# A change to a kernel

A Trainium2 kernel in Tile. Each change is traced through the code before it is run; then its result is given, and at the end why.

## The inputs

From the reference program:

~~~python
D_MODEL = 1024
BATCH = 1
SEQ = 512
DEPTH = 1
POOL_WINDOWS = (2, 4, 8, 16)
N_POOL_GROUPS = len(POOL_WINDOWS)
POOL_WIDTH = D_MODEL // 2
POOL_GROUP = POOL_WIDTH // N_POOL_GROUPS
N_HEADS = 4
HEAD_DIM = D_MODEL // 16
V_HEAD_DIM = 2 * HEAD_DIM
QK_WIDTH = N_HEADS * 2 * HEAD_DIM
ATTN_WIDTH = N_HEADS * V_HEAD_DIM
Q_BLOCK = 128
OFF_POOL = 0
OFF_Q = OFF_POOL + POOL_WIDTH
OFF_K = OFF_Q + QK_WIDTH
OFF_V = OFF_K + QK_WIDTH
OFF_GP = OFF_V + ATTN_WIDTH
OFF_GA = OFF_GP + D_MODEL
IN_WIDTH = OFF_GA + D_MODEL
N_GROUPS = 4
EXPERTS_PER_GROUP = 8
N_EXPERTS = N_GROUPS * EXPERTS_PER_GROUP
TOP_K = 2
D_EXPERT = D_MODEL // 2
ROW_BLOCK = 512
EPS = 1e-6
kernel_name = "hybrid_pool_diffattn_hmoe_block"
_drawn_inputs = setup_inputs
def setup_inputs(seed: int = 0) -> dict:
    key = jax.random.key(seed)
    ks = jax.random.split(key, 24)
    f32 = jnp.float32
    nrm = lambda k, shape, fan: jax.random.normal(k, shape, f32) * (fan ** -0.5)
    gain = lambda k, shape: 1.0 + 0.02 * jax.random.normal(k, shape, f32)
    L = DEPTH
    return {
        "x": jax.random.normal(ks[0], (BATCH, SEQ, D_MODEL), f32),
        "norm1_g": gain(ks[1], (L, D_MODEL)),
        "w_in": nrm(ks[2], (L, D_MODEL, IN_WIDTH), D_MODEL),
        "pool_w": nrm(ks[3], (L, N_POOL_GROUPS, POOL_GROUP, POOL_GROUP), POOL_GROUP),
        "pool_scale": gain(ks[4], (L, POOL_WIDTH)),
        "w_pool_up": nrm(ks[5], (L, POOL_WIDTH, D_MODEL), POOL_WIDTH),
        "q_norm_g": gain(ks[6], (L, HEAD_DIM)),
        "k_norm_g": gain(ks[7], (L, HEAD_DIM)),
        "lambda_q1": 0.1 * jax.random.normal(ks[8], (L, HEAD_DIM), f32),
        "lambda_k1": 0.1 * jax.random.normal(ks[9], (L, HEAD_DIM), f32),
        "lambda_q2": 0.1 * jax.random.normal(ks[10], (L, HEAD_DIM), f32),
        "lambda_k2": 0.1 * jax.random.normal(ks[11], (L, HEAD_DIM), f32),
        "subln_g": gain(ks[12], (L, V_HEAD_DIM)),
        "w_attn_up": nrm(ks[13], (L, ATTN_WIDTH, D_MODEL), ATTN_WIDTH),
        "w_out": nrm(ks[14], (L, D_MODEL, D_MODEL), D_MODEL),
        "norm2_g": gain(ks[15], (L, D_MODEL)),
        "w_router_group": nrm(ks[16], (L, D_MODEL, N_GROUPS), D_MODEL),
        "b_router_group": 0.01 * jax.random.normal(ks[17], (L, N_GROUPS), f32),
        "w_router_expert": nrm(ks[18], (L, D_MODEL, N_EXPERTS), D_MODEL),
        "b_router_expert": 0.01 * jax.random.normal(ks[19], (L, N_EXPERTS), f32),
        "w_expert_gate": nrm(ks[20], (L, N_EXPERTS, D_MODEL, D_EXPERT), D_MODEL),
        "w_expert_up": nrm(ks[21], (L, N_EXPERTS, D_MODEL, D_EXPERT), D_MODEL),
        "w_expert_down": nrm(ks[22], (L, N_EXPERTS, D_EXPERT, D_MODEL), D_EXPERT),
    }
def setup_inputs(seed=0):
    import zlib
    import numpy as np
    out = dict(_drawn_inputs(seed))
    spreads = {}
    factors = {'pool_scale': 11.037,
     'q_norm_g': 3.502,
     'k_norm_g': 5.683,
     'lambda_k1': 8.0,
     'lambda_q2': 8.0,
     'subln_g': 11.306,
     'b_router_group': 20.548,
     'b_router_expert': 16.386,
     'norm2_g': 4.089}
    for name, (base, spread) in spreads.items():
        noise = np.random.default_rng([zlib.crc32(name.encode()), seed]).standard_normal(out[name].shape)
        drawn = base * np.exp(spread * noise) if base else spread * noise
        out[name] = __import__('jax').numpy.asarray(drawn.astype(out[name].dtype))
    for name, factor in factors.items():
        out[name] = (out[name] * factor).astype(out[name].dtype)
    return out
~~~

## The kernel

This version passes the check below. Parts that the changes do not touch are left out, as marked.

~~~python
import math
from contextlib import ExitStack
import concourse.bass as bass
import concourse.tile as tile
from concourse import mybir
from concourse.bass import ds
from concourse._compat import with_exitstack
F32 = mybir.dt.float32
F32R = mybir.dt.float32r
BF16 = mybir.dt.bfloat16
F16 = mybir.dt.float16
I32 = mybir.dt.int32
U32 = mybir.dt.uint32
AF = mybir.ActivationFunctionType
OP = mybir.AluOpType
AX = mybir.AxisListType
ET = mybir.EngineType
SEQ, D = 512, 1024
NT, ND = SEQ // 128, D // 128
H, HD = 4, 64
POOL_W = (2, 4, 8, 16)
OFF_POOL, OFF_Q, OFF_K, OFF_V, OFF_GP, OFF_GA = 0, 512, 1024, 1536, 2048, 3072
NG, EPG, NE = 4, 8, 32
DE = 512
CAP = 64
NOV = 16
EPS = 1e-6
LAM_INIT = 0.8 - 0.6 * math.exp(-0.3 * 0)
NEG = -1.0e30
HN_SCALE = 2.0 ** 10
W_SCALE = 2.0 ** 14
NBIG = 23
NSM = 6
WARM = 12
LEAD = 6
OUT_ORDER = ((0, 0), (1, 0), (0, 1), (2, 0), (1, 1), (3, 0), (2, 1), (3, 1))
STG = 2
PF = (6, 4, 3, 5)
P_OVER = 6
HOLD = 2
@with_exitstack
def hybrid_block_kernel(
    ctx: ExitStack,
    tc: tile.TileContext,
    x: bass.AP,
    norm1_g: bass.AP,
    w_in: bass.AP,
    pool_w: bass.AP,
    pool_scale: bass.AP,
    w_pool_up: bass.AP,
    q_norm_g: bass.AP,
    k_norm_g: bass.AP,
    lambda_q1: bass.AP,
    lambda_k1: bass.AP,
    lambda_q2: bass.AP,
    lambda_k2: bass.AP,
# ... lines 57 to 68 left out
):
# ... lines 70 to 74 left out
    const = ctx.enter_context(tc.tile_pool(name="const", bufs=1))
    tiny = ctx.enter_context(tc.tile_pool(name="tiny", bufs=3))
    big = ctx.enter_context(tc.tile_pool(name="big", bufs=NBIG))
    sm = ctx.enter_context(tc.tile_pool(name="sm", bufs=NSM))
    psum = ctx.enter_context(tc.tile_pool(name="psum", bufs=8, space=bass.MemoryType.PSUM))
    ctx.enter_context(tc.manual_schedule())
    names = iter(range(10 ** 6))
    def S(shape, dt=F32, name="s"):
        return big.tile(shape, dt, tag="S", name=f"{name}{next(names)}")
    def T(name="t"):
        return sm.tile([128, 512], F32, tag="T", name=f"{name}{next(names)}")
    def T_half(name):
        return sm.tile([128, 1024], F16, tag="T", name=f"{name}{next(names)}")
    def bank(name="b", shape=(128, 512)):
        return psum.tile(list(shape), F32, tag="B", name=f"{name}{next(names)}")
    def small(shape, tag, dt=F32, bufs=3):
        return tiny.tile(shape, dt, tag=tag, name=f"{tag}{next(names)}", bufs=bufs)
    mm = nc.tensor.matmul
    tt = nc.vector.tensor_tensor
    ts = nc.vector.tensor_scalar
    stt = nc.vector.scalar_tensor_tensor
    def f(ap):
        return ap.bitcast(F32)
    xt = [S([128, 2, D], name="x") for _ in range(2)]
    def x_tile(t):
        return xt[t // 2][:, t % 2, :]
    def load_x(t):
        nc.sync.dma_start(x_tile(t), x_rows[t * 128:(t + 1) * 128, :])
    def bcast(ap, n):
        return bass.AP(tensor=ap.tensor, offset=ap.offset, ap=[[0, 128], [1, n]])
    pieces = []
    for c0 in (OFF_Q, OFF_K, OFF_V, OFF_POOL, OFF_GP, OFF_GP + 512, OFF_GA):
        pieces += [(w_in, 0, c0), (w_in, 4, c0)]
    pieces += [(w_pool_up, 0, 0), (w_pool_up, 0, 512), (w_attn_up, 0, 0)]
    pieces += [(w_in, 0, OFF_GA + 512), (w_in, 4, OFF_GA + 512), (w_attn_up, 0, 512)]
    N_GEMM = len(pieces)
# ... lines 111 to 113 left out
    def stage_to(n):
        while n_loaded[0] < min(n, len(pieces)):
            i = n_loaded[0]
            w, k0, c0 = pieces[i]
            st = S([128, 4, 512], name="w")
            nc.sync.dma_start(st, w[k0 * 128:(k0 + 4) * 128, c0:c0 + 512].rearrange("(k p) c -> p k c", p=128))
            staged[i] = st
            n_loaded[0] += 1
    def split_to(n):
        while n_split[0] < min(n, 4 * len(pieces)):
            i, c = divmod(n_split[0], 4)
            if c == 0:
                stage_to(i + 1)
                ready[i] = (S([128, 4, 512], F32R, name="wh"), S([128, 4, 512], F32R, name="wl"))
            src, hi, lo = staged[i][:, c, :], ready[i][0][:, c, :], ready[i][1][:, c, :]
            if pieces[i][0] is w_in:
                g = g1c[:, pieces[i][1] + c:pieces[i][1] + c + 1]
                nc.scalar.mul(hi, src, g)
                stt(lo, src, g, f(hi), op0=OP.mult, op1=OP.subtract)
            else:
                nc.scalar.copy(hi, src)
                tt(lo, src, f(hi), op=OP.subtract)
            if c == 3:
                del staged[i]
                stage_to(i + STG)
            n_split[0] += 1
    g1c = const.tile([128, ND], F32, name="g1c")
    load_x(0)
    load_x(1)
    nc.sync.dma_start(g1c, bass.AP(tensor=norm1_g.tensor, offset=norm1_g.offset, ap=[[1, 128], [128, ND]]))
    stage_to(1)
    for t in range(2, NT):
        load_x(t)
    stage_to(2)
    jp = const.tile([128, 128], F32, name="jp")
    nc.gpsimd.iota(jp, pattern=[[1, 128]], base=0, channel_multiplier=-1, allow_small_or_imprecise_dtypes=True)
    ident = const.tile([128, 128], F32, name="ident")
    ts(ident, jp, 0.0, None, op0=OP.is_equal)
    ident_h = const.tile([128, 128], F16, name="ident_h")
    mhalf = const.tile([128, 8], F32, name="mhalf")
    nc.gpsimd.memset(mhalf, -0.5)
    def rsqrt(r, ms):
        nc.gpsimd.tensor_tensor(r, ms, mhalf[:, :ms.shape[-1]], op=OP.pow)
    qk_g = const.tile([128, 2], F32, name="qk_g")
    lam_v = T("lam_v")[:, :4 * HD].rearrange("p (i d) -> p i d", i=4)
    cols = const.tile([128, 8], F32, name="cols")
    wgrp = T("wgrp")[:, :512].rearrange("p (g d) -> p g d", g=4)
    wr = const.tile([128, ND, NG + NE], F32, name="wr")
    br = const.tile([128, NG + NE], F32, name="br")
    for i, g in enumerate((q_norm_g, k_norm_g)):
        for m in range(2):
            nc.sync.dma_start(qk_g[m * 64:(m + 1) * 64, i:i + 1],
                              bass.AP(tensor=g.tensor, offset=g.offset, ap=[[1, 64], [1, 1]]))
    stage_to(4)
    for i, v in enumerate((lambda_q1, lambda_k1, lambda_q2, lambda_k2)):
        nc.sync.dma_start(lam_v[:, i, :], bcast(v, HD))
    nc.sync.dma_start(cols[:, 0:4], bass.AP(tensor=pool_scale.tensor, offset=pool_scale.offset,
# ... lines 171 to 175 left out
    g2c = const.tile([128, ND], F32, name="g2c")
    g2p = const.tile([128, ND], F32, name="g2p")
# ... lines 178 to 182 left out
    rc = const.tile([128, 16], F32, name="rc")
    neglam = const.tile([128, 1], F32, name="neglam")
    dist = T("dist")[:, :SEQ]
    nc.gpsimd.iota(dist, pattern=[[-1, SEQ]], base=SEQ - 128, channel_multiplier=1,
                   allow_small_or_imprecise_dtypes=True)
    nc.gpsimd.affine_select(dist, dist, pattern=[[-1, SEQ]], base=SEQ - 128, channel_multiplier=1,
                            compare_op=OP.is_ge, fill=-NEG)
    nc.gpsimd.iota(rc, pattern=[[1, 16]], base=1, channel_multiplier=0, allow_small_or_imprecise_dtypes=True)
    def late_consts():
# ... lines 192 to 200 left out
        lsum = const.tile([128, 2], F32, name="lsum")
# ... lines 202 to 208 left out
    rst = const.tile([128, NT], F32, name="rst")
    def h_norm(t):
        xn = S([128, 2, D], name="xn")
        ss = small([128, 1], "ss")
        nc.scalar.activation(xn[:, 1, :], x_tile(t), AF.Square, accum_out=ss)
        ms = small([128, 1], "ms")
        ts(ms, ss, 1.0 / D, EPS, op0=OP.mult, op1=OP.add)
        rsqrt(rst[:, t:t + 1], ms)
        nc.vector.tensor_scalar(xn[:, 0, :], x_tile(t), rst[:, t:t + 1], None, op0=OP.mult)
        return xn
    def h_transpose(t, xn):
        for half in range(2):
            p = bank("tx", (128, 4, 128))
            for j in range(4):
                c = half * 4 + j
                nc.tensor.transpose(p[:, j, :], xn[:, 0, c * 128:(c + 1) * 128], ident)
            hi, lo = hT[half]
            s = slice(t * 128, (t + 1) * 128)
            nc.scalar.copy(hi[:, :, s], p)
            tt(lo[:, :, s], p, f(hi[:, :, s]), op=OP.subtract)
    def tok_unit(b, i, kh, t, src, first, last, mid=None):
        whi, wlo = ready[i]
        ahi, alo = src[kh]
        s = slice(t * 128, (t + 1) * 128)
        for k in range(4):
            mm(b, ahi[:, k, s], whi[:, k, :], start=first and k == 0, stop=False)
            mm(b, ahi[:, k, s], wlo[:, k, :], start=False, stop=False)
            mm(b, alo[:, k, s], whi[:, k, :], start=False, stop=last and k == 3)
            if k == 1 and mid:
                mid()
    def ch_unit(b, i, blk, src, first, last):
        whi, wlo = ready[i]
        ahi, alo = src
        s = slice(blk * 128, (blk + 1) * 128)
        for k in range(4):
            mm(b, whi[:, k, s], ahi[:, k, :], start=first and k == 0, stop=False)
            mm(b, whi[:, k, s], alo[:, k, :], start=False, stop=False)
            mm(b, wlo[:, k, s], ahi[:, k, :], start=False, stop=last and k == 3)
    qkT = {}
    def qk_norm(b):
# ... lines 249 to 259 left out
        return qs
    def qk_transpose(qs, which, t):
        p = bank("tq", (128, 4, 128))
        for h in range(H):
            nc.tensor.transpose(p[:, h, :], qs[:, h * 128:(h + 1) * 128], ident)
        if t == 0:
            qkT[which] = S([128, H, SEQ], name="qkT")
        dst = qkT[which]
        nc.scalar.mul(dst[:, :, t * 128:(t + 1) * 128], p, qk_g[:, which:which + 1])
    oT = []
    def attention():
        st = {}
# ... lines 272 to 294 left out
        def combine(c):
            i, h = divmod(c, H)
            n = (i + 1) * 128
            ssum = st["s", i]
            p0, p1 = st.pop(("p", c))
            r = small([128, 1], "r1")
            nc.vector.reciprocal(r, ssum[:, h, 1:2])
            cf = small([128, 1], "cf")
            stt(cf, r, neglam, ssum[:, h, 0:1], op0=OP.mult, op1=OP.mult)
            stt(p0[:, :n], p1[:, :n], cf, p0[:, :n], op0=OP.mult, op1=OP.add)
            st["a", c] = p0
        def transpose_a(c):
            i, h = divmod(c, H)
            a = st.pop(("a", c))
            b = bank("ta", (128, 4, 128))
            for j in range(i + 1):
                nc.tensor.transpose(b[:, j, :], a[:, j * 128:(j + 1) * 128], ident)
            aT = T("aT")
            nc.scalar.copy(aT[:, :(i + 1) * 128], b[:, :i + 1, :].rearrange("p a b -> p (a b)"))
            st["aT", c] = aT
        def av(c):
            i, h = divmod(c, H)
            if h == 0:
                st["o", i] = bank("o", (128, H, 128))
            aT = st.pop(("aT", c))
            for j in range(i + 1):
                mm(st["o", i][:, h, :], aT[:, j * 128:(j + 1) * 128], vv[:, j, h * 128:(h + 1) * 128],
                   start=j == 0, stop=j == i)
# ... lines 323 to 338 left out
        def o_transpose(i):
            if i == 0:
                oT.extend((S([128, H, SEQ], F32R, name="oTh"), S([128, H, SEQ], F32R, name="oTl")))
            on = st.pop(("on", i))
            b = bank("to", (128, H, 128))
            for h in range(H):
                nc.tensor.transpose(b[:, h, :], on[:, h * 128:(h + 1) * 128], ident)
            s = slice(i * 128, (i + 1) * 128)
            nc.scalar.mul(oT[0][:, :, s], b, cols[:, 4:5])
            stt(oT[1][:, :, s], b, cols[:, 4:5], f(oT[0][:, :, s]), op0=OP.mult, op1=OP.subtract)
# ... lines 349 to 364 left out
    def pool_group(g, b):
        w = POOL_W[g]
        PAD = 16
# ... lines 368 to 391 left out
    def tick():
        unit_no[0] += 1
        u = unit_no[0]
        split_to(u + LEAD + max(0, u - 4 * N_GEMM))
        due = [x for x in tasks if x[0] <= u]
        for x in due:
            tasks.remove(x)
        for x in due:
            x[1]()
    def after(n, fn):
        tasks.append((unit_no[0] + n, fn))
# ... lines 403 to 421 left out
    split_to(8)
    def qk_done(b, which, t):
        qs = qk_norm(b)
        after(4, lambda: qk_transpose(qs, which, t))
    for t in range(NT):
        tok_unit(bq[t], 1, 1, t, hT, False, True)
        qk_done(bq[t], 0, t)
        tick()
    bk = [bank("k") for _ in range(NT)]
    for kh in range(2):
        for t in range(NT):
# ... lines 433 to 437 left out
    def att_step():
        for _ in att:
            after(2, att_step)
            break
    after(5, att_step)
    vv = S([128, NT, SEQ], name="v")
    bv = [bank("v") for _ in range(NT)]
    for kh in range(2):
        for t in range(NT):
# ... lines 447 to 450 left out
    def ch_group(i0, src2, evac):
        bs = [bank("g") for _ in range(4)]
        for kh in range(len(src2)):
            i = i0 + kh
            for blk in range(4):
                ch_unit(bs[blk], i, blk, src2[kh], kh == 0, kh == len(src2) - 1)
                if kh == len(src2) - 1:
                    evac(blk, bs[blk])
                tick()
    def evac_u(g, b):
        gen = pool_group(g, b)
        next(gen)
        after(2, lambda: next(gen))
        after(4, lambda: next(gen))
    ch_group(6, hT, evac_u)
    gate_raw = {}
    def evac_gate(n):
        gate_raw[n] = S([128, 4, SEQ], name="gate")
        def go(blk, b):
            nc.scalar.copy(gate_raw[n][:, blk, :], b)
        return go
    ch_group(8, hT, evac_gate(0))
    ch_group(10, hT, evac_gate(1))
    ch_group(12, hT, evac_gate(2))
    def sigmoid(n):
        for blk in range(4):
            nc.scalar.activation(gate_raw[n][:, blk, :], gate_raw[n][:, blk, :], AF.Sigmoid)
    merged = {}
    def evac_pool(n):
        def go(blk, b):
            tt(gate_raw[n][:, blk, :], b, gate_raw[n][:, blk, :], op=OP.mult)
        return go
    def evac_attn(n):
        def go(blk, b):
            if blk == 0:
                merged[n] = (S([128, 4, SEQ], F32R, name="mh"), S([128, 4, SEQ], F32R, name="ml"))
            m = T("m")[:, :SEQ]
            tt(m, b, gate_raw[2 + n][:, blk, :], op=OP.mult)
            tt(m, m, gate_raw[n][:, blk, :], op=OP.add)
            hi, lo = merged[n]
            nc.scalar.copy(hi[:, blk, :], m)
            tt(lo[:, blk, :], m, f(hi[:, blk, :]), op=OP.subtract)
        return go
    sigmoid(0)
    ch_group(14, [yT], evac_pool(0))
    sigmoid(1)
    ch_group(15, [yT], evac_pool(1))
    for _ in att:
        pass
    sigmoid(2)
    ch_group(16, [oT], evac_attn(0))
    gate_raw[3] = S([128, 4, SEQ], name="gate")
    def evac_ga1(blk, b):
        nc.scalar.activation(gate_raw[3][:, blk, :], b, AF.Sigmoid)
    ch_group(17, hT, evac_ga1)
    stage_to(len(pieces))
    acc = [S([128, 2, D], name="acc") for _ in range(2)]
    def acc_t(t):
        return acc[t // 2][:, t % 2, :]
    for t in range(2):
        nc.sync.dma_start(acc[t], x_rows[t * 256:(t + 1) * 256, :].rearrange("(t p) d -> p t d", p=128))
# ... lines 512 to 514 left out
    for e in range(0, NE, 2):
        for w in "guq" if e == NE - 2 else "gud":
            for part in range(4 if w == "q" else 2):
                for par in range(2):
                    order.append((w, e + par, part))
    e_next = [0]
    def expert_ap(w, e, half):
        e = ds(e, 1) if isinstance(e, int) else e
        if w == "q":
            return w_down[e].rearrange("e (p j) n -> p (e j) n", j=4)[:, :, 256 * half:256 * (half + 1)]
        if w == "d":
            return w_down[e].rearrange("e (p j) n -> p (e j) n", j=4)[:, 2 * half:2 * half + 2, :]
        src = w_gate if w == "g" else w_up
        return src[e].rearrange("e (p j) n -> p (e j) n", j=8)[:, 4 * half:4 * half + 4, :]
    def prefetch(n):
        for _ in range(n):
            if e_next[0] < len(order):
                key = order[e_next[0]]
                e_next[0] += 1
                st = S({"d": [128, 2, 1024], "q": [128, 4, 256]}.get(key[0], [128, 4, 512]), name="e")
                nc.sync.dma_start(st, expert_ap(*key))
                ew[key] = st
    hn = []
    iota_g = const.tile([128, NG], F32, name="iota_g")
    nc.gpsimd.iota(iota_g, pattern=[[-1, NG]], base=NG, channel_multiplier=0, allow_small_or_imprecise_dtypes=True)
    iota_u = const.tile([128, NE], F32, name="iota_u")
    nc.gpsimd.iota(iota_u, pattern=[[1, NE]], base=0, channel_multiplier=0, allow_small_or_imprecise_dtypes=True)
    slot1 = const.tile([128, CAP], F32, name="slot1")
    nc.gpsimd.iota(slot1, pattern=[[1, CAP]], base=1, channel_multiplier=0, allow_small_or_imprecise_dtypes=True)
    ones_b = const.tile([128, 128], BF16, name="ones_b")
    nc.gpsimd.memset(ones_b, 1.0)
    tri = const.tile([128, 128], BF16, name="tri")
    ts(tri, jp, 0.0, None, op0=OP.is_gt)
    A_b = const.tile([128, NT, NE], BF16, name="A_b")
    R1 = const.tile([128, NT, NE], F32, name="R1")
    Wst = const.tile([128, NT, NE, 2], F16, name="Wst")
    sel = {}
    first = {}
    def x2_half(t, hf, b):
        a = acc_t(t)[:, hf * 512:(hf + 1) * 512]
        tt(a, b, a, op=OP.add)
        if hf == 0:
            sel[t] = {"ss": small([128, 2], "ss2", bufs=4)}
        nc.scalar.activation(T("sq2")[:, :512], a, AF.Square, accum_out=sel[t]["ss"][:, hf:hf + 1])
    def x2_rstd(t):
        ss = sel[t]["ss"]
        ms = small([128, 1], "ms")
        tt(ms, ss[:, 0:1], ss[:, 1:2], op=OP.add)
        ts(ms, ms, HN_SCALE ** -2 / D, HN_SCALE ** -2 * EPS, op0=OP.mult, op1=OP.add)
        sel[t]["r"] = small([128, 1], "r2", bufs=4)
        rsqrt(sel[t]["r"], ms)
    def hn_split(t):
        hn_hi(t)
        hn_lo(t, 0, ND)
    def hn_parts(t):
        return (z[:, t] for z in hn)
    def x2_cols(t):
        return acc_t(t).rearrange("p (q j) -> p j q", j=ND)
    def hn_hi(t):
        if t == 0:
            hn.extend(S([128, NT, ND, 128], F16, name="hn") for _ in range(2))
        hi, _ = hn_parts(t)
        nc.scalar.mul(hi, x2_cols(t), sel[t]["r"])
    def hn_lo(t, j0, j1):
        hi, lo = hn_parts(t)
        stt(lo[:, j0:j1], x2_cols(t)[:, j0:j1], sel[t]["r"], hi[:, j0:j1], op0=OP.mult, op1=OP.subtract)
    def rt_transpose(t, hf):
        sel[t]["T", hf] = T("xgT")[:, :512].rearrange("p (j q) -> p j q", j=4)
        p = bank("th", (128, 4, 128))
        for j in range(4):
            c = hf * 4 + j
            nc.tensor.transpose(p[:, j, :], acc_t(t)[:, c * 128:(c + 1) * 128], ident)
        nc.scalar.copy(sel[t]["T", hf], p)
    def rt_logits(t, *halves):
        if t in (0, NT - 1) and 0 in halves:
            first["lg", t] = bank("lg", (128, NT, 128))
        q = sel[t]
        q["lg"] = first["lg", NT - 1 if t == NT - 1 else 0][:, t]
        for hf in halves:
            for j in range(4 * hf, 4 * hf + 4):
                mm(q["lg"][:, :NG + NE], q["T", hf][:, j % 4, :], wr[:, j, :], start=j == 0, stop=j == ND - 1)
    def select_ops(t):
        q = sel[t]
        lg = small([128, NG + NE], "lg", bufs=4)
        stt(lg, q["lg"][:, :NG + NE], q["r"], br, op0=OP.mult, op1=OP.add)
        yield
        mg = small([128, 1], "mg", bufs=4)
        nc.vector.tensor_reduce(mg, lg[:, :NG], axis=AX.X, op=OP.max)
        yield
        cand = small([128, NG], "cand")
        best = small([128, 1], "best")
        stt(cand, lg[:, :NG], mg, iota_g, op0=OP.is_equal, op1=OP.mult)
        yield
        nc.vector.tensor_reduce(best, cand, axis=AX.X, op=OP.max)
        yield
        pen = small([128, NG], "pen")
        ts(pen, iota_g, best, NEG, op0=OP.not_equal, op1=OP.mult)
        yield
        le = small([128, NG, EPG], "le", bufs=4)
        tt(le, lg[:, NG:].rearrange("p (g e) -> p g e", e=EPG), pen[:, :, None].to_broadcast([128, NG, EPG]),
           op=OP.add)
        yield
        le = le.rearrange("p g e -> p (g e)")
        top = small([128, 8], "top", bufs=4)
        nc.vector.max(top, le)
        yield
        idx = small([128, 8], "idx", U32)
        nc.vector.max_index(idx, top, le)
        yield
        idf = small([128, 2], "idf", bufs=4)
        nc.vector.tensor_copy(idf, idx[:, 0:2])
        yield
        o1 = small([128, NE], "o1", bufs=4)
        ts(o1, iota_u, idf[:, 0:1], None, op0=OP.is_equal)
        yield
        stt(A_b[:, t, :], iota_u, idf[:, 1:2], o1, op0=OP.is_equal, op1=OP.add)
        yield
        q["v"] = (lg, le, mg, top, idf, o1)
    def rt_select(*tiles):
        gens = [select_ops(t) for t in tiles]
        while gens:
            for g in list(gens):
                try:
                    next(g)
                except StopIteration:
                    gens.remove(g)
    def rt_rank(t):
        rk = sel[t]["lg"][:, 64:64 + NE]
        for s in range(t):
            mm(rk, ones_b, A_b[:, s, :], start=s == 0, stop=False)
        mm(rk, tri, A_b[:, t, :], start=t == 0, stop=True)
        stt(R1[:, t, :], rk, 1.0, A_b[:, t, :], op0=OP.add, op1=OP.mult)
    def rt_weights(t):
        lg, le, mg, top, idf, o1 = sel[t]["v"]
        nm = small([128, 2], "nm")
        ts(nm[:, 0:1], mg, -1.0, None, op0=OP.mult)
        ts(nm[:, 1:2], top[:, 0:1], -1.0, None, op0=OP.mult)
        ex = small([128, NG + NE], "ex")
        sums = small([128, 2], "sums")
# ... lines 654 to 660 left out
        ps = small([128, 1], "ps")
        ts(pp, pv, rs[:, 1:2], None, op0=OP.mult)
        tt(ps, pp[:, 0:1], pp[:, 1:2], op=OP.add)
        rp = small([128, 1], "rp")
        nc.vector.reciprocal(rp, ps)
        ts(pp, pp, rs[:, 0:1], rp, op0=OP.mult, op1=OP.mult)
        wt = small([128, NE], "wt")
        ts(wt, o1, pp[:, 0:1], W_SCALE, op0=OP.mult, op1=OP.mult)
        o2 = small([128, NE], "o2")
        ts(o2, iota_u, idf[:, 1:2], pp[:, 1:2], op0=OP.is_equal, op1=OP.mult)
        stt(wt, o2, W_SCALE, wt, op0=OP.mult, op1=OP.add)
        nc.vector.tensor_copy(Wst[:, t, :, 0], wt)
        tt(Wst[:, t, :, 1], wt, Wst[:, t, :, 0], op=OP.subtract)
    def ranked(t):
        rt_rank(t)
        prep_P(0, t, t + 1, first)
    def gather_first(t, ks=(0, 1)):
        gather(P_of(first), 4 * CAP, t, t + 1, first, ks)
    def out_proj():
        i = N_GEMM
        bs = [bank("wo") for _ in range(NT)]
        prefetch(PF[0])
        for kq in range(2):
            for t in range(NT):
                tok_unit(bs[t], i + kq, kq, t, merged, kq == 0, kq == 1)
                if kq == 1:
                    x2_half(t, 0, bs[t])
                    after(2, lambda t=t: rt_transpose(t, 0))
                tick()
        prefetch(PF[1])
        last = NT - 1
        bs = {}
        mid = None
        for n, (t, kq) in enumerate(OUT_ORDER):
            if kq == 0:
                bs[t] = bank("wo")
            tok_unit(bs[t], i + 2 + kq, kq, t, merged, kq == 0, kq == 1, mid)
            mid = None
            if kq == 1:
                x2_half(t, 1, bs[t])
                x2_rstd(t)
                if t < last:
                    mid = lambda t=t: rt_transpose(t, 1)
                    after(1, lambda t=t: hn_split(t))
                    after(2, lambda t=t: rt_logits(t, 0, 1))
                    after(2, lambda t=t: rt_select(t))
                if t < last - 1:
                    after(3, lambda t=t: ranked(t))
            if n == 6:
                rt_logits(last, 0)
            tick()
        prefetch(PF[2])
        assert not tasks, tasks
        gather_first(0, (0,))
# ... lines 715 to 718 left out
        ranked(last - 1)
        gather_first(1)
        gather_first(last - 1, (0,))
        rt_select(last)
        rt_rank(last)
        gather_first(last - 1, (1,))
        prep_P(0, last, last + 1, first)
        hn_lo(last, 0, 4)
        hn_lo(last, 4, 8)
        prefetch(PF[3])
        gather_first(last)
        groups[0] = first
        for t in range(NT):
            rt_weights(t)
    def make_P(P, col, sl):
        ne, n_slot = P.shape[1:]
        tt(P, sl[:, None, :].to_broadcast([128, ne, n_slot]), col[:, :, None].to_broadcast([128, ne, n_slot]),
           op=OP.is_equal)
    def gather(P, n, t0, t1, st, ks=(0, 1)):
        per = 512 // n
        if t0 == 0 and 0 in ks:
            st["b"] = [bank("xg", (128, per, n)) for _ in range(ND // per)]
            st["x"] = S([128, ND, n], name="xT") if ND * n > 512 else \
                T("xT")[:, :ND * n].rearrange("p (j s) -> p j s", j=ND)
        for k in ks:
            for i, b in enumerate(st["b"]):
                for t in range(t0, t1):
                    for j in range(per):
                        mm(b[:, j, :], hn[k][:, t, i * per + j, :], P(t),
                           start=t + k + j == 0, stop=t == NT - 1 and k == 1 and j == per - 1)
                if t1 == NT and k == 1:
                    jj = slice(i * per, (i + 1) * per)
                    tt(st["x"][:, jj, :], b, g2p[:, jj, None].to_broadcast([128, per, n]), op=OP.mult)
        return st["x"]
    def scatter_mats(Pp, np_, w):
        b = bank("tp", (128, 4, 128))
        for t in range(NT):
            mm(b[:np_, t, :], Pp(t), ident_h, start=True, stop=True)
        PT = T("PT")[:, :SEQ].bitcast(F32R)
        nc.vector.tensor_copy(PT[:np_], b[:np_].rearrange("p a b -> p (a b)"))
        bw = bank("ws")
        ne = w.shape[2]
        for t in range(NT):
            mm(bw[:np_, :2 * ne], Pp(t), w[:, t].rearrange("p e k -> p (e k)"), start=t == 0, stop=t == NT - 1)
        ws = small([128, 4], "ws")
        nc.vector.tensor_copy(ws[:np_, :2 * ne], bw[:np_, :2 * ne])
        wv = small([128, 1], "wv")
        for par in range(ne):
            s = slice(par * CAP, (par + 1) * CAP)
            ts(wv[s], ws[s, 2 * par:2 * par + 1], ws[s, 2 * par + 1:2 * par + 2], 1.0 / W_SCALE, op0=OP.add, op1=OP.mult)
        return PT, wv
    def ffn_in(b, xs, w, half):
        for k in range(4):
            j = half * 4 + k
            for par in range(len(xs)):
                s = slice(par * CAP, (par + 1) * CAP)
                mm(b[s, :], xs[par][:, j, :], w[par][:, k, :], start=j == 0, stop=j == 7)
    def ffn_h(bg_, bu, np_):
        sg = T("sg")[:, :512]
        nc.scalar.activation(sg[:np_], bg_[:np_], AF.Silu)
        h = T("h")[:, :512].rearrange("p (j q) -> p j q", j=4)
        tt(h[:np_], bu[:np_].rearrange("p (q j) -> p j q", j=4), sg[:np_].rearrange("p (q j) -> p j q", j=4),
           op=OP.mult)
        return h
    def ffn_hT(h, np_):
        b = bank("ht", (128, 4, 128))
        for j in range(4):
            nc.tensor.transpose(b[:, j, :np_], h[:np_, j, :], ident[:np_, :np_])
        hTt = T("hT")[:, :512].rearrange("p (j q) -> p j q", j=4)
        nc.vector.tensor_copy(hTt[:, :, :np_], b[:, :, :np_])
        return hTt
    def quarter_down(hTt, wv, w, q, np_, yhl=None, by=None):
        split = len(w) == 2 and isinstance(w[0], list)
        n = len(w[0]) if split else len(w)
        y = (bank("y") if by is None else by)[:, :256]
        for j in range(4):
            for par in range(n):
                s = slice(par * CAP, (par + 1) * CAP)
                r = w[j // 2][par][:, j % 2, q * 256:(q + 1) * 256] if split else w[par][:, j, :]
                mm(y[s, :], hTt[:, j, s], r, start=j == 0, stop=j == 3)
        if yhl is None:
            yhl = T("yq")[:, :512].bitcast(F32R).rearrange("p (k c) -> p k c", k=2)
        nc.scalar.mul(yhl[:np_, 0], y[:np_], wv[:np_])
        stt(yhl[:np_, 1], y[:np_], wv[:np_], f(yhl[:np_, 0]), op0=OP.mult, op1=OP.subtract)
        return yhl
    def quarter_scatter(PT, q, yhl, np_, store, bs=None):
        cs = slice(q * 256, (q + 1) * 256)
        for tp in range(NT // 2):
            b = (bank("sc") if bs is None else bs).rearrange("p (i c) -> p i c", i=2)
            for i in range(2):
                t = 2 * tp + i
                for k in range(2):
                    mm(b[:, i, :], PT[:np_, t * 128:(t + 1) * 128], yhl[:np_, k, :], start=k == 0, stop=k == 1)
            a = acc[tp][:, :, cs]
            tt(a, b, a, op=OP.add)
            if store:
                nc.sync.dma_start(out_rows[tp * 256:(tp + 1) * 256, cs].rearrange("(t p) c -> p t c", p=128), a)
    def take(w, e, part):
        return [ew.pop((w, e + par, part)) for par in range(2)]
    groups = {}
    def prep_P(g, t0, t1, st):
        if t0 == 0:
            st["P"] = T_half("P")[:, :NT * 4 * CAP].rearrange("p (t e s) -> p t e s", t=NT, e=4)
        for t in range(t0, t1):
            make_P(st["P"][:, t], R1[:, t, 4 * g:4 * g + 4], slot1)
    def P_of(st):
        return lambda t: st["P"][:, t].rearrange("p e s -> p (e s)")
    out_proj()
    prev = None
    ov_i = const.tile([128, NOV + 1], I32, name="ov_i")
    offs = const.tile([128, NOV], F32, name="offs")
    def list_overflow():
        cnt = bank("cnt")
        for t in range(NT):
            mm(cnt[:, :NE], ones_b, A_b[:, t, :], start=t == 0, stop=t == NT - 1)
        nb = const.tile([128, NE], F32, name="nb")
        ts(nb, cnt[:, :NE], float(CAP), None, op0=OP.is_gt)
        for b in range(2, SEQ // CAP):
            stt(nb, cnt[:, :NE], float(b * CAP), nb, op0=OP.is_gt, op1=OP.add)
        end = const.tile([128, 2, NE], F32, name="end")
        nc.vector.tensor_copy(end[:, 0, :], nb)
        k, cur = 1, 0
        while k < NE:
            nc.vector.tensor_copy(end[:, 1 - cur, :k], end[:, cur, :k])
            tt(end[:, 1 - cur, k:], end[:, cur, k:], end[:, cur, :NE - k], op=OP.add)
            cur, k = 1 - cur, 2 * k
        iota_o = const.tile([128, NOV], F32, name="iota_o")
        nc.gpsimd.iota(iota_o, pattern=[[1, NOV]], base=0, channel_multiplier=0, allow_small_or_imprecise_dtypes=True)
        before = T("before")[:, :NOV * NE].rearrange("p (i e) -> p i e", i=NOV)
        tt(before, end[:, cur, None, :].to_broadcast([128, NOV, NE]), iota_o[:, :, None].to_broadcast([128, NOV, NE]),
           op=OP.is_le)
        ov = const.tile([128, NOV + 1], F32, name="ov")
        nc.vector.tensor_reduce(ov[:, :NOV], before, axis=AX.X, op=OP.add)
        ts(ov[:, :NOV], ov[:, :NOV], float(NE - 1), None, op0=OP.min)
        nc.vector.tensor_copy(ov[:, NOV:], end[:, cur, NE - 1:])
        nc.vector.tensor_copy(ov_i, ov)
        tt(before, before, nb[:, None, :].to_broadcast([128, NOV, NE]), op=OP.mult)
        nc.vector.tensor_reduce(offs, before, axis=AX.X, op=OP.add)
        tt(offs, iota_o, offs, op=OP.subtract)
        ts(offs, offs, 1.0, float(CAP), op0=OP.add, op1=OP.mult)
    def run_overflow():
        n_over = nc.values_load(ov_i[0:1, NOV:NOV + 1], min_val=0, max_val=NOV - 1)
        w = S([128, 4, 512], name="ow")
        scr = S([128, 4, 512], name="oscr")
        xT = scr[:, 0].rearrange("p (j s) -> p j s", j=ND)
        sg, hTt = scr[:, 1], scr[:, 3].rearrange("p (j q) -> p j q", j=4)
        h = scr[:, 2].rearrange("p (j q) -> p j q", j=4)
        P = T_half("oP")[:, :NT * CAP].rearrange("p (t s) -> p t s", t=NT)
        PT = T("oPT")[:, :SEQ].bitcast(F32R)
        yq = T("oy")[:, :512].bitcast(F32R).rearrange("p (k c) -> p k c", k=2)
        banks = [bank("ob") for _ in range(7)]
        rcol = small([128, NT], "rcol", bufs=1)
        wcol = small([128, NT, 2], "wcol", F16, bufs=1)
        wv = small([128, 4], "owv", bufs=1)
        with tc.For_i(0, n_over, 1) as i:
            e = nc.values_load(ov_i[0:1, ds(i, 1)], min_val=0, max_val=NE - 1)
            ts(rcol, R1[:, :, ds(e, 1)].rearrange("p t o -> p (t o)"), offs[:, ds(i, 1)], None, op0=OP.subtract)
            nc.vector.tensor_copy(wcol, Wst[:, :, ds(e, 1), :].rearrange("p t o k -> p t (o k)"))
            bx, bt, bw = banks[0].rearrange("p (j s) -> p j s", j=ND), banks[1], banks[2]
            for t in range(NT):
                make_P(P[:, t:t + 1], rcol[:, t:t + 1], slot1)
                for j in range(ND):
                    for k in range(2):
                        mm(bx[:, j, :], hn[k][:, t, j, :], P[:, t, :], start=t == 0 and j + k == 0,
                           stop=t == NT - 1 and j + k == ND)
                mm(bw[:CAP, :2], P[:, t, :], wcol[:, t, :], start=t == 0, stop=t == NT - 1)
                mm(bt[:CAP, t * 128:(t + 1) * 128], P[:, t, :], ident_h, start=True, stop=True)
            tt(xT, bx, g2p[:, :, None].to_broadcast([128, ND, CAP]), op=OP.mult)
            nc.vector.tensor_copy(PT[:CAP], bt[:CAP])
            nc.vector.tensor_copy(wv[:CAP, 0:2], bw[:CAP, :2])
            ts(wv[:CAP, 2:3], wv[:CAP, 0:1], wv[:CAP, 1:2], 1.0 / W_SCALE, op0=OP.add, op1=OP.mult)
            for k, b in (("g", banks[3]), ("u", banks[4])):
                for half in range(2):
                    nc.sync.dma_start(w, expert_ap(k, ds(e, 1), half))
                    ffn_in(b, [xT], [w], half)
            nc.scalar.activation(sg[:CAP], banks[3][:CAP], AF.Silu)
            tt(h[:CAP], banks[4][:CAP].rearrange("p (q j) -> p j q", j=4),
               sg[:CAP].rearrange("p (q j) -> p j q", j=4), op=OP.mult)
            bh = banks[1].rearrange("p (j q) -> p j q", j=4)
            for j in range(4):
                nc.tensor.transpose(bh[:, j, :CAP], h[:CAP, j, :], ident[:CAP, :CAP])
            nc.vector.tensor_copy(hTt[:, :, :CAP], bh[:, :, :CAP])
            for q in range(4):
                wq = w.rearrange("p a b -> p (a b)")[:, :1024].rearrange("p (j c) -> p j c", j=4)
                nc.sync.dma_start(wq, expert_ap("q", ds(e, 1), q))
                quarter_down(hTt, wv[:, 2:3], [wq], q, CAP, yq, banks[5])
                quarter_scatter(PT, q, yq, CAP, False, banks[6])
    for p in range(NE // 2):
        e = 2 * p
        g = p // 2
        st = groups[g]
        c0 = (p % 2) * 2 * CAP
        xs = [st["x"][:, :, c0 + par * CAP:c0 + (par + 1) * CAP] for par in range(2)]
        bg_ = bank("gate")
        for half in range(2):
            ffn_in(bg_, xs, take("g", e, half), half)
        prefetch(4)
        following = {}
        if p % 2 == 1 and g + 1 < NE // 4:
            prep_P(g + 1, 0, NT, following)
        bu = bank("up")
        for half in range(2):
            ffn_in(bu, xs, take("u", e, half), half)
        prefetch(4 - HOLD * (p == P_OVER))
        h = ffn_h(bg_, bu, 128)
        PT, wv = scatter_mats(lambda t: P_of(st)(t)[:, c0:c0 + 2 * CAP], 128, Wst[:, :, e:e + 2, :])
        if following:
            gather(P_of(following), 4 * CAP, 0, NT, following)
            groups[g + 1] = following
        hTt = ffn_hT(h, 128)
        if prev:
            quarter_scatter(*prev)
        last_pair = p == NE // 2 - 1
        halves = None if last_pair else [take("d", e, half) for half in range(2)]
        yq = {}
        for q in range(4):
            w = take("q", e, q) if last_pair else halves
            yq[q] = quarter_down(hTt, wv, w, q, 128)
            if q > 0:
                quarter_scatter(PT, q - 1, yq[q - 1], 128, last_pair)
        prev = (PT, 3, yq[3], 128, last_pair)
        if p == P_OVER:
            run_overflow()
        prefetch(4 + HOLD * (p == P_OVER))
        if p == 1:
            list_overflow()
    quarter_scatter(*prev)
_INS = ['x', 'norm1_g', 'w_in', 'pool_w', 'pool_scale', 'w_pool_up', 'q_norm_g', 'k_norm_g', 'lambda_q1', 'lambda_k1',
        'lambda_q2', 'lambda_k2', 'subln_g', 'w_attn_up', 'w_out', 'norm2_g', 'w_router_group', 'b_router_group',
        'w_router_expert', 'b_router_expert', 'w_expert_gate', 'w_expert_up', 'w_expert_down']
_OUTS = [((1, 512, 1024), 'float32')]
def kernel(**inputs):
    import numpy as _np
    import concourse.bacc as _bacc
    from concourse.bass_utils import run_bass_kernel_spmd as _run
    nc = _bacc.Bacc("TRN2", target_bir_lowering=False, num_devices=1)
    arrays, args = {}, []
    for name in _INS:
        a = _np.ascontiguousarray(inputs[name])
        arrays[f"in_{name}_dram"] = a
        args.append(nc.dram_tensor(f"in_{name}_dram", a.shape, mybir.dt.from_np(a.dtype), kind="ExternalInput").ap())
    for i, (shape, dtype) in enumerate(_OUTS):
        args.append(nc.dram_tensor(f"out_{i}_dram", shape, mybir.dt.float32, kind="ExternalOutput").ap())
    with tile.TileContext(nc) as tc:
        hybrid_block_kernel(tc, *args)
    r = _run(nc, [arrays], core_ids=[0])
    return r.results[0]["out_0_dram"]
~~~

## The check

Each version is built for the chip and then run in the instruction-level simulator with its race detector on. The run must end, and the outputs must be finite and agree with the reference within bounds. A version can fail by a data race, a semaphore race, a deadlock, NaN or inf, wrong values, a read of memory that it has not written, or a refusal by the build. The simulator fills memory that was never written with NaN and refuses most reads of bytes that still belong to an earlier tile. Tile gives a tile its slot at its first write; tiles of one tag take their slots in the order in which the code first writes them, while other ready work may be reordered; a deadlock over slots is found when the kernel is built.

## Change 1, to the kernel above

~~~diff
--- before.py
+++ after.py
@@ -29,8 +29,8 @@
 NEG = -1.0e30
 HN_SCALE = 2.0 ** 10
 W_SCALE = 2.0 ** 14
-NBIG = 23
-NSM = 6
+NBIG = 22
+NSM = 10
 WARM = 12
 LEAD = 6
 OUT_ORDER = ((0, 0), (1, 0), (0, 1), (2, 0), (1, 1), (3, 0), (2, 1), (3, 1))
@@ -547,7 +547,12 @@
     ts(tri, jp, 0.0, None, op0=OP.is_gt)
     A_b = const.tile([128, NT, NE], BF16, name="A_b")
     R1 = const.tile([128, NT, NE], F32, name="R1")
-    Wst = const.tile([128, NT, NE, 2], F16, name="Wst")
+    Wst = const.tile([128, NT, NE, 3], F16, name="Wst")
+    tok_id = const.tile([128, NT], F32, name="tok_id")
+    nc.gpsimd.iota(tok_id, pattern=[[128, NT]], base=1, channel_multiplier=1, allow_small_or_imprecise_dtypes=True)
+    nc.gpsimd.tensor_copy(Wst[:, :, :, 2], tok_id[:, :, None].to_broadcast([128, NT, NE]))
+    tok_row = const.tile([128, SEQ], F32, name="tok_row")
+    nc.gpsimd.iota(tok_row, pattern=[[1, SEQ]], base=1, channel_multiplier=0, allow_small_or_imprecise_dtypes=True)
     sel = {}
     first = {}
     def x2_half(t, hf, b):
@@ -734,14 +739,16 @@
         ne, n_slot = P.shape[1:]
         tt(P, sl[:, None, :].to_broadcast([128, ne, n_slot]), col[:, :, None].to_broadcast([128, ne, n_slot]),
            op=OP.is_equal)
-    def gather(P, n, t0, t1, st, ks=(0, 1)):
+    def gather(P, n, t0, t1, st, ks=(0, 1), part=None):
         per = 512 // n
+        if t0 == 0 and 0 in ks and part in (None, 0):
+            st["x"] = S([128, ND, n], name="xT")
+        which = range(ND // per) if part is None else range(2 * part, 2 * part + 2)
         if t0 == 0 and 0 in ks:
-            st["b"] = [bank("xg", (128, per, n)) for _ in range(ND // per)]
-            st["x"] = S([128, ND, n], name="xT") if ND * n > 512 else \
-                T("xT")[:, :ND * n].rearrange("p (j s) -> p j s", j=ND)
+            st.setdefault("b", {}).update({i: bank("xg", (128, per, n)) for i in which})
         for k in ks:
-            for i, b in enumerate(st["b"]):
+            for i in which:
+                b = st["b"][i]
                 for t in range(t0, t1):
                     for j in range(per):
                         mm(b[:, j, :], hn[k][:, t, i * per + j, :], P(t),
@@ -750,23 +757,22 @@
                     jj = slice(i * per, (i + 1) * per)
                     tt(st["x"][:, jj, :], b, g2p[:, jj, None].to_broadcast([128, per, n]), op=OP.mult)
         return st["x"]
-    def scatter_mats(Pp, np_, w):
-        b = bank("tp", (128, 4, 128))
+    def slot_info(P, e):
+        bw = bank("ws")
         for t in range(NT):
-            mm(b[:np_, t, :], Pp(t), ident_h, start=True, stop=True)
+            mm(bw[:, :6], P(t), Wst[:, t, e:e + 2, :].rearrange("p e k -> p (e k)"), start=t == 0, stop=t == NT - 1)
+        ws = small([128, 6], "ws", bufs=4)
+        nc.vector.tensor_copy(ws, bw[:, :6])
+        wv = small([128, 1], "wv", bufs=4)
+        for par in range(2):
+            r = slice(par * CAP, (par + 1) * CAP)
+            ts(wv[r], ws[r, 3 * par:3 * par + 1], ws[r, 3 * par + 1:3 * par + 2], 1.0 / W_SCALE, op0=OP.add,
+               op1=OP.mult)
+        return ws, wv
+    def scatter_mat(ws):
         PT = T("PT")[:, :SEQ].bitcast(F32R)
-        nc.vector.tensor_copy(PT[:np_], b[:np_].rearrange("p a b -> p (a b)"))
-        bw = bank("ws")
-        ne = w.shape[2]
-        for t in range(NT):
-            mm(bw[:np_, :2 * ne], Pp(t), w[:, t].rearrange("p e k -> p (e k)"), start=t == 0, stop=t == NT - 1)
-        ws = small([128, 4], "ws")
-        nc.vector.tensor_copy(ws[:np_, :2 * ne], bw[:np_, :2 * ne])
-        wv = small([128, 1], "wv")
-        for par in range(ne):
-            s = slice(par * CAP, (par + 1) * CAP)
-            ts(wv[s], ws[s, 2 * par:2 * par + 1], ws[s, 2 * par + 1:2 * par + 2], 1.0 / W_SCALE, op0=OP.add, op1=OP.mult)
-        return PT, wv
+        ts(PT, tok_row, ws[:, 2:3], None, op0=OP.is_equal)
+        return PT
     def ffn_in(b, xs, w, half):
         for k in range(4):
             j = half * 4 + k
@@ -813,6 +819,23 @@
             tt(a, b, a, op=OP.add)
             if store:
                 nc.sync.dma_start(out_rows[tp * 256:(tp + 1) * 256, cs].rearrange("(t p) c -> p t c", p=128), a)
+    def half_down(hTt, wv, w, hf):
+        y = bank("y")
+        for j in range(4):
+            for par in range(2):
+                r = slice(par * CAP, (par + 1) * CAP)
+                mm(y[r, :], hTt[:, j, r], w[j // 2][par][:, j % 2, hf * 512:(hf + 1) * 512], start=j == 0, stop=j == 3)
+        hi, lo = (T(n)[:, :512].bitcast(F32R) for n in ("yh", "yl"))
+        nc.scalar.mul(hi, y, wv)
+        stt(lo, y, wv, f(hi), op0=OP.mult, op1=OP.subtract)
+        return hi, lo
+    def half_scatter(PT, hf, y2):
+        for t in range(NT):
+            b = bank("sc")
+            for k in range(2):
+                mm(b, PT[:, t * 128:(t + 1) * 128], y2[k], start=k == 0, stop=k == 1)
+            a = acc_t(t)[:, hf * 512:(hf + 1) * 512]
+            tt(a, b, a, op=OP.add)
     def take(w, e, part):
         return [ew.pop((w, e + par, part)) for par in range(2)]
     groups = {}
@@ -873,7 +896,7 @@
         with tc.For_i(0, n_over, 1) as i:
             e = nc.values_load(ov_i[0:1, ds(i, 1)], min_val=0, max_val=NE - 1)
             ts(rcol, R1[:, :, ds(e, 1)].rearrange("p t o -> p (t o)"), offs[:, ds(i, 1)], None, op0=OP.subtract)
-            nc.vector.tensor_copy(wcol, Wst[:, :, ds(e, 1), :].rearrange("p t o k -> p t (o k)"))
+            nc.vector.tensor_copy(wcol, Wst[:, :, ds(e, 1), 0:2].rearrange("p t o k -> p t (o k)"))
             bx, bt, bw = banks[0].rearrange("p (j s) -> p j s", j=ND), banks[1], banks[2]
             for t in range(NT):
                 make_P(P[:, t:t + 1], rcol[:, t:t + 1], slot1)
@@ -903,46 +926,61 @@
                 nc.sync.dma_start(wq, expert_ap("q", ds(e, 1), q))
                 quarter_down(hTt, wv[:, 2:3], [wq], q, CAP, yq, banks[5])
                 quarter_scatter(PT, q, yq, CAP, False, banks[6])
+    info = {}
+    def infos(g):
+        for par in range(2):
+            c = par * 2 * CAP
+            st = groups[g]
+            info[2 * g + par] = slot_info(lambda t: P_of(st)(t)[:, c:c + 2 * CAP], 4 * g + 2 * par)
     for p in range(NE // 2):
         e = 2 * p
         g = p // 2
         st = groups[g]
         c0 = (p % 2) * 2 * CAP
+        last_pair = p == NE // 2 - 1
         xs = [st["x"][:, :, c0 + par * CAP:c0 + (par + 1) * CAP] for par in range(2)]
+        more = g + 1 < NE // 4
+        if p % 2 == 0 and more:
+            groups[g + 1] = {}
+            prep_P(g + 1, 0, NT, groups[g + 1])
         bg_ = bank("gate")
         for half in range(2):
             ffn_in(bg_, xs, take("g", e, half), half)
         prefetch(4)
-        following = {}
-        if p % 2 == 1 and g + 1 < NE // 4:
-            prep_P(g + 1, 0, NT, following)
         bu = bank("up")
         for half in range(2):
             ffn_in(bu, xs, take("u", e, half), half)
         prefetch(4 - HOLD * (p == P_OVER))
         h = ffn_h(bg_, bu, 128)
-        PT, wv = scatter_mats(lambda t: P_of(st)(t)[:, c0:c0 + 2 * CAP], 128, Wst[:, :, e:e + 2, :])
-        if following:
-            gather(P_of(following), 4 * CAP, 0, NT, following)
-            groups[g + 1] = following
+        if prev:
+            half_scatter(*prev)
+        if p == 0:
+            infos(0)
+        PT = scatter_mat(info[p][0])
+        wv = info[p][1]
         hTt = ffn_hT(h, 128)
-        if prev:
-            quarter_scatter(*prev)
-        last_pair = p == NE // 2 - 1
-        halves = None if last_pair else [take("d", e, half) for half in range(2)]
-        yq = {}
-        for q in range(4):
-            w = take("q", e, q) if last_pair else halves
-            yq[q] = quarter_down(hTt, wv, w, q, 128)
-            if q > 0:
-                quarter_scatter(PT, q - 1, yq[q - 1], 128, last_pair)
-        prev = (PT, 3, yq[3], 128, last_pair)
+        if more:
+            gather(P_of(groups[g + 1]), 4 * CAP, 0, NT, groups[g + 1], part=p % 2)
+            if p % 2 == 1:
+                infos(g + 1)
+        if last_pair:
+            yq = {}
+            for q in range(4):
+                yq[q] = quarter_down(hTt, wv, take("q", e, q), q, 128)
+                if q > 0:
+                    quarter_scatter(PT, q - 1, yq[q - 1], 128, True)
+            quarter_scatter(PT, 3, yq[3], 128, True)
+            break
+        halves = [take("d", e, half) for half in range(2)]
+        y0 = half_down(hTt, wv, halves, 0)
+        y1 = half_down(hTt, wv, halves, 1)
+        half_scatter(PT, 0, y0)
+        prev = (PT, 1, y1)
         if p == P_OVER:
             run_overflow()
         prefetch(4 + HOLD * (p == P_OVER))
         if p == 1:
             list_overflow()
-    quarter_scatter(*prev)
 _INS = ['x', 'norm1_g', 'w_in', 'pool_w', 'pool_scale', 'w_pool_up', 'q_norm_g', 'k_norm_g', 'lambda_q1', 'lambda_k1',
         'lambda_q2', 'lambda_k2', 'subln_g', 'w_attn_up', 'w_out', 'norm2_g', 'w_router_group', 'b_router_group',
         'w_router_expert', 'b_router_expert', 'w_expert_gate', 'w_expert_up', 'w_expert_down']
~~~

### Trace

1. Hunks in order.
 - Constants: `NBIG` 23→22 (tag "S"), `NSM` 6→10 (tag "T").
 - `Wst` grows to `[128, NT, NE, 3]`; `tok_id` and `tok_row` are added (two GpSimd iotas, one GpSimd copy).
 - `gather` gains `part`; `st["b"]` becomes a dict; `st["x"]` always comes from `S`.
 - `scatter_mats` is replaced by `slot_info` (bank "ws", small tags "ws"/"wv" with 4 bufs) and `scatter_mat` (T "PT").
 - `half_down` and `half_scatter` are added: full banks "y" and "sc", T tiles "yh" and "yl".
 - `run_overflow` slices `Wst[..., 0:2]`.
 - The pair loop is reordered: P of the next group is made at even p, its gather is split over two pairs, and the last pair breaks out.

2. Bytes of the two pools. The largest "S" tile is 8192 B (`[128, 4, 512]` F32) and "T" is 2048 B. Before: 23·8192 + 6·2048 = 200704. After: 22·8192 + 10·2048 = 200704. The trade is neutral.

3. The remaining SBUF. The Trainium skill's SBUF page gives about 208 KiB usable, so about 12,100 B are left for `const` and `tiny`. Printed `const` tiles unpadded come to about 7996 B, including `tok_row` 2048 and `Wst` 768. Printed `tiny` tags come to about 3508 B. The sum, 11504 B, leaves about 620 B for the tags in left-out code. If each slot is rounded up to 32 B per partition, the printed tiles come to about 13.2 KB, which would not fit. The left-out tags and the exact rounding cannot be settled here, so the space question stays open as a risk.

4. `Wst[:, :, :, 2]`. Values are 1 + 128t + partition, at most 512, exact in F16. `rt_weights` writes only indices 0 and 1 in printed lines, so index 2 survives. The GpSimd operands are SBUF. `tok_row` counts 1..512 along the free dimension in every partition.

5. `slot_info`. `bw[:, :6]` is P(t)ᵀ (128 slots) times 2 experts × 3 values. Slots 0–63 use columns 0..2 and slots 64–127 use columns 3..5. The weight reads `3 * par` and `3 * par + 1` match. `scatter_mat`, however, reads `ws[:, 2:3]` for all 128 partitions. Question: for slots of the second expert, is column 2 the token id? Column 2 is Σ P·Wst[t, e, 2], and index 2 holds the token id whatever the expert, so column 2 and column 5 are equal. An empty slot sums to 0, and no `tok_row` value is 0, so its row is zero. Closed.

6. `half_down`: y is `[128, 512]` F32, exactly one bank; par 0 writes partitions 0–63 and par 1 writes 64–127, which are different quadrants. `half_scatter` multiplies F32R `PT` by hi and lo. "T" live at a pair's end: y0 (2), y1 (2), PT (1), P of two groups (2); with 10 slots no blocked first write shows there.

7. Now the loss of an "S" slot. Which "S" tiles are live when the first expert group's `xT` is first written? The code order in `out_proj` is `prefetch(PF[0])`, `prefetch(PF[1])`, `prefetch(PF[2])`, then `prefetch(PF[3])`, then `gather_first(last)`. `PF = (6, 4, 3, 5)`, which sums to 18 tiles. No expert tile is taken before the pair loop, so all 18 stay live: g and u and d of experts 0 and 1 (12 tiles), then g (4) and u (2) of experts 2 and 3.

8. Others live at that point: `acc` is 2 tiles, read to the end of the kernel. `hn` is 2 tiles of `[128, NT, ND, 128]` F16, 8192 B each, read by every later gather. The merged tiles, the split w_out tiles, the gates and the `x` tiles have had their last reads by the end of the projection. So 2 + 2 + 18 = 22 slots.

9. The `xT` slot. `st["x"] = S([128, ND, n], name="xT")` is called at `gather_first(0, (0,))`, but a tile receives its slot at its first write. That write is `tt(st["x"][:, jj, :], b, g2p...)`, guarded by `if t1 == NT and k == 1`. It is reached only in `gather_first(last)`, after `prefetch(PF[3])`. Tiles of tag "S" get first written in code order, so all 18 weight DMAs precede it. `xT` is the 23rd tile: with `NBIG = 23` it takes the last slot, which agrees with the constants of the passing code; with `NBIG = 22` none is free.

10. Can any of the 22 be released without `xT`? The weight tiles are read first by `ffn_in(bg_, xs, take("g", e, half), half)` at p = 0, whose stationary operand is `xs`, a slice of `groups[0]["x"]`, that same `xT`. The u tiles are read with the same `xs`; the d tiles need `hTt`, derived from both. `acc` is read by `half_scatter` later still, and `hn` is needed by the gathers of groups 1–7. Nothing frees a slot: `xT` waits for a weight's release, and that weight's reader waits for `xT`. The left-out lines of `out_proj` (715–718) could hide another order, but the printed `prefetch(PF[3])` stands before `gather_first(last)` either way.

11. Remaining places. In `gather` with `part=0` then 1, banks 0–1 then 2–3 are used, the tile is shared, and `st["P"]` is made at even p; the bank count stays at or under 8. `info[p]` for p = 0 is filled by `infos(0)` before `scatter_mat(info[p][0])`, and for later groups at odd p. The only prefetch that the `break` on the last pair skips has nothing left to load. No fault shows.

12. Forecast. The slot cycle of steps 7 to 10 is certain on every schedule, since first writes of a tag keep code order, and it is found while the kernel is built. The space total of step 3 is a possible build refusal but stays unproven. A deadlock over the "S" slots is expected.

Verdict before the run: it deadlocks (chance of passing: 4 in 100).

### Result

The version was refused by the build.

~~~text
ValueError: Not enough space for pool "sm" with 20 kb per partition, max_allocated=0 in MemoryType.SB. There was 17.875 kb per partition left
  Pool allocated at kernel.py:78
  line 1001, in kernel: hybrid_block_kernel(tc, *args)
~~~

## Trying a fix

The build places "sm" at line 78, where 17.875 kb per partition remain; `NSM = 10` slots of 2048 B ask for 20 kb. Step 2's swap keeps `big` plus `sm` at 196 kb, but the change also adds `tok_row` (2048 B), a third `Wst` column (256 B), `tok_id` and extra "ws"/"wv" slots, the risk left open in step 3. Eight "T" slots, 16 kb, fit. Behind this stands the cycle of steps 7 to 10: 18 weight tiles, two `acc` and two `hn` fill all 22 "S" slots before `xT`. The same slip recurs at even p: the part 0 gather writes the next `xT` while the old one is still read. Restoring `NBIG = 23` would leave only 9.875 kb, so `PF` must sum to 16.

~~~diff
--- before.py
+++ after.py
@@ -31,10 +31,10 @@
 W_SCALE = 2.0 ** 14
 NBIG = 22
-NSM = 10
+NSM = 8
 WARM = 12
 LEAD = 6
 OUT_ORDER = ((0, 0), (1, 0), (0, 1), (2, 0), (1, 1), (3, 0), (2, 1), (3, 1))
 STG = 2
-PF = (6, 4, 3, 5)
+PF = (5, 4, 3, 4)
 P_OVER = 6
 HOLD = 2
~~~

Pool "sm" needs 16 kb of 17.875. In the pair loop "S" peaks at 2 + 2 + 2 + 16 = 22. "T" peaks at 7, in `run_overflow`: P, `PT`, two y tiles and its own three. The last pair needs 4 + 4 + 8 = 16 weights, all loaded. The risk is the front part, whose left-out lines may need a 23rd "S" slot, or a numerical fault hidden so far. A pass is likelier than not. Chance of passing: 77 in 100.

The patched version passed the check.

The run confirms that the patched version builds and passes the check; it was not run on a chip. The patch cures the fault for the check, giving up two "T" slots and two prefetched weights. The `PF` hunk was not tested alone. "so `PF` must sum to 16" is too strong: 17 leaves `xT` the 22nd slot, and at even p the "d" readers need no new `xT`. The forecast's 23rd slot guessed at left-out lines.

## Why change 1 failed

The rule that decides, that a pool must fit in what the pools opened before it leave, comes from the message. Padded to 32 B, the change's extra small tiles come to 2400 B. Before it, with one more "S" slot and a 12 KiB "sm", 18304 + 2400 − 8192 − 12288 = 224 B were spare; that margin protected these lines, and 2400 − 224 = 2176 B is the shortage.

On a chip. The build refuses this version, so no program exists and nothing reaches a chip.

The trace in hindsight. Step 3 went wrong. It found that with slots rounded to 32 B the printed tiles "would not fit", then called the rounding something that "cannot be settled here". The rounding is a stated rule of Tile: SBUF tiles are padded to 32 B per partition.

Recounted with it, printed `const` is 8192 B and printed `tiny` about 5 KB. With 200704 B for the two large pools the total passes the about 208 KiB that step 3 takes from the Trainium skill's SBUF page, before any left-out tag. Step 12 then ranked a build refusal below the slot cycle.

Steps 7 to 10 may describe a real second fault: 2 + 2 + 18 tiles against 22 slots before `xT` is first written. No run showed it: the refusal at the pool comes first, so step 12's claim that the build finds the cycle did not hold for this version. The patched version does not have it: `PF = (5, 4, 3, 4)` leaves 20 tiles, and `xT` takes the 21st slot.

Step 6 counted one P too many. At a pair's end only one P can still be needed, since `infos` has made the last reads of a group's P before the first down projection of that group. The error did not affect the outcome.

To carry over. When a change trades slots between pools evenly but also adds constant tiles or bufs, add every pool up with 32 B padding per tile before looking at schedules. A printed sum already over the limit decides the case, because left-out tiles can only add to it.
